# A change to a kernel

A Trainium2 kernel in raw Bass for eight cores. Each change is traced through the code before it is run; then its result is given, and at the end why.

## The inputs

From the reference program:

~~~python
D_MODEL = 1024
BATCH = 8
SEQ = 2048
DEPTH = 4
DEC_BATCH = 128
DEC_SEQ = 4
PAST_LEN = 16384
PAGE_SIZE = 128
N_MIXERS = 2
N_CONV = (DEPTH + 1) // 2
N_POOL = DEPTH // 2
CONV_W = 3
POOL_WINDOWS = (2, 4, 8, 16)
N_POOL_GROUPS = len(POOL_WINDOWS)
POOL_GROUP = D_MODEL // N_POOL_GROUPS
POOL_HIST = max(POOL_WINDOWS) - 1
D_FF = 2816
N_NORMS = 6
EPS = 1e-6
kernel_name = "macaron_conv_pool_hybrid_step"
def setup_inputs(seed: int = 0) -> dict:
    key = jax.random.key(seed)
    ks = jax.random.split(key, 14)
    f32 = jnp.float32
    nrm = lambda k, shape, sc: jax.random.normal(k, shape, f32) * sc
    return {
        "x_prompt": nrm(ks[0], (BATCH, SEQ, D_MODEL), 1.0),
        "x_sample": nrm(ks[1], (DEC_BATCH, DEC_SEQ, D_MODEL), 1.0),
        "state_conv": nrm(ks[2], (N_CONV, DEC_BATCH, CONV_W - 1, D_MODEL), 1.0),
        "state_pool": nrm(ks[3], (N_POOL, DEC_BATCH, POOL_HIST, D_MODEL), 1.0),
        "norm_gains": 1.0 + nrm(ks[4], (DEPTH, N_NORMS, D_MODEL), 0.1),
        "ffn_w_gate": nrm(ks[5], (DEPTH, 2, D_MODEL, D_FF), D_MODEL ** -0.5),
        "ffn_w_up": nrm(ks[6], (DEPTH, 2, D_MODEL, D_FF), D_MODEL ** -0.5),
        "ffn_w_down": nrm(ks[7], (DEPTH, 2, D_FF, D_MODEL), D_FF ** -0.5),
        "conv_w_in": nrm(ks[8], (N_CONV, D_MODEL, 3 * D_MODEL), D_MODEL ** -0.5),
        "conv_kernel": nrm(ks[9], (N_CONV, CONV_W, D_MODEL), CONV_W ** -0.5),
        "conv_w_out": nrm(ks[10], (N_CONV, D_MODEL, D_MODEL), D_MODEL ** -0.5),
        "pool_w_group": nrm(ks[11], (N_POOL, N_POOL_GROUPS, POOL_GROUP, POOL_GROUP), POOL_GROUP ** -0.5),
        "pool_scale": 1.0 + nrm(ks[12], (N_POOL, D_MODEL), 0.1),
    }
~~~

## The kernel

This version passes the check below. Parts that the changes do not touch are left out, as marked.

~~~python
import heapq
import numpy as np
import concourse.bass as bass
import concourse.mybir as mybir
from concourse.bass_utils import run_bass_kernel_spmd
F32 = mybir.dt.float32
BF16 = mybir.dt.bfloat16
AF = mybir.ActivationFunctionType
ALU = mybir.AluOpType
AX = mybir.AxisListType
D = 1024
NCH = 8
NFC = 22
G0 = 16
NPR = 1024
NSS = 8
NTOK = 1056
TS = 352
NTILE = 3
NPASS = 2
PAD = 16
ACW = PAD + TS
EPS = 1e-6
# ... lines 24 to 32 stand in the diff
def c_act(n, sb=False):
    return 0.172 + 0.000833 * n + (0.022 if sb else 0.0)
# ... lines 35 to 41 stand in the diff
class Sched:
    def __init__(self, nc):
        self.nc = nc
        self.ops = []
        self.lastw = {}
        self.readers = {}
        self.sem = {n: nc.alloc_semaphore("s_" + n) for n in ("pe", "act", "dve", "pool")}
# ... lines 49 to 62 left out
    def op(self, eng, fns, cost, reads=(), writes=(), vts=(), prio=0, margin=0.0, dma=None, nbytes=0,
           tbl=None, final=False, wvt=False):
        o = Op()
        o.idx = len(self.ops)
        o.eng = eng
        o.fns = fns if isinstance(fns, list) else [fns]
        o.cost = cost
        o.prio = (prio, o.idx)
        o.margin = margin
        o.tbl = tbl
        o.final = final
        o.dma = (self.dma_sem(dma), nbytes) if dma else None
        deps = {}
        def dep(d, kind):
            if d is not None and d is not o:
                if deps.get(d.idx, "war") == "war":
                    deps[d.idx] = kind
        for r in reads:
            dep(self.lastw.get(r), "raw")
        for w in writes:
            dep(self.lastw.get(w), "waw")
            for q in self.readers.get(w, ()):
                dep(q, "war")
        for r in reads:
            self.readers.setdefault(r, []).append(o)
        for w in writes:
            self.lastw[w] = o
            self.readers[w] = []
        o.valloc = []
        o.vuse = list(vts)
        for v in vts:
            if not self.vt_ops[v]:
# ... lines 95 to 101 stand in the diff
        o.ndep = len(deps)
        for d in deps:
            self.ops[d].succ.append(o)
        o.ready = 0.0
        o.end = None
        o.bank = None
        self.ops.append(o)
# ... lines 109 to 121 left out
    def deadlines(self):
# ... lines 123 to 128 left out
        for o in reversed(self.glob):
            d = due.get(o.idx, t + 50.0)
            end = d + o.cost
            for q in o.succ:
                end = min(end, late[q.idx] - (0.0 if q.eng == o.eng else LAT[o.eng]) - q.margin)
            for i in self.after.get(o.idx, ()):
                end = min(end, late[i] - LAT[o.eng])
# ... lines 136 to 151 left out
    def run(self):
# ... lines 153 to 157 left out
        self.after = {}
# ... lines 159 to 182 left out
        while done < n:
            best = None
            for e in engs:
# ... lines 186 to 191 left out
                while a:
                    pr, i = a[0]
                    o = ops[i]
                    if o.valloc:
# ... lines 196 to 199 left out
                        st = max(free[e], max(banks[b]["t"] for b in bk))
                    else:
                        st = free[e]
# ... lines 203 to 235 left out
            st, e, i, ina = best
# ... lines 237 to 351 left out
    def emit(self, streams, finals):
# ... lines 353 to 355 left out
        class FirstWait:
# ... lines 357 to 359 left out
            def __getattr__(self, name):
# ... lines 361 to 363 left out
                def g(*a, **k):
                    ins = attr(*a, **k)
                    if self._pend is not None and hasattr(ins, "_wait_ge"):
                        s_, v_ = self._pend
                        self._pend = None
                        ins._wait_ge(s_, v_)
# ... lines 370 to 380 left out
        with nc.Block() as block:
# ... lines 382 to 394 left out
            def _(h):
                replay("sp", h)
                for s, v in finals.items():
                    h.wait_ge(sem(s), v)
def build_program():
    nc = bass.Bass("TRN2", target_bir_lowering=False)
    S = Sched(nc)
    TW = NCH * TS
    x_in = nc.dram_tensor("x_in", [NPASS, NTILE, 128, TW], F32, kind="ExternalInput").ap()
    sconv = nc.dram_tensor("sconv", [2, NPASS, 128, NCH * 16], F32, kind="ExternalInput").ap()
    spool = nc.dram_tensor("spool", [2, NPASS, 128, NCH * NSS * 19], F32, kind="ExternalInput").ap()
# ... lines 406 to 410 left out
    params_d = nc.dram_tensor("params", [128, 256], F32, kind="ExternalInput").ap()
    y_o = nc.dram_tensor("y_o", [NPASS, NTILE, 128, TW], F32, kind="ExternalOutput").ap()
    cs_p = nc.dram_tensor("cs_p", [2, 128, NCH * 2], F32, kind="ExternalOutput").ap()
    cs_s = nc.dram_tensor("cs_s", [2, NPASS, 128, NCH * 16], F32, kind="ExternalOutput").ap()
    ps_p = nc.dram_tensor("ps_p", [2, 128, NCH * PAD], F32, kind="ExternalOutput").ap()
    ps_s = nc.dram_tensor("ps_s", [2, NPASS, 128, NCH * NSS * 19], F32, kind="ExternalOutput").ap()
    sb = nc.alloc_sbuf_tensor
    x = [sb(f"x{t}", [128, NCH, TS], F32) for t in range(NTILE)]
    h = [sb(f"h{t}", [128, NCH, TS], BF16) for t in range(NTILE)]
    accb = [sb(f"acc{t}", [128, NCH, ACW], F32) for t in range(NTILE + 1)]
# ... lines 421 to 427 stand in the diff
        return f, w, [("h", t, c) if own else ("sqp", c) for c in range(NCH)]
# ... lines 429 to 435 stand in the diff
    tiny = sb("tiny", [128, 1], F32)
    invc = sb("invc", [128, 4, PAD], F32)
    chist = sb("chist", [128, NCH, 16], F32)
    csamp = sb("csamp", [128, NCH, 16], F32)
    convh = sb("convh", [128, 2, NCH, 2], F32)
    poolh = sb("poolh", [128, 2, NCH, PAD], F32)
    pinit = sb("pinit", [128, 4], F32)
    tmpf = sb("tmpf", [128, 2, PAD], F32)
    wins = sb("wins", [128, 2, 64], F32)
    SCR = 2368
    scr = sb("scr", [128, SCR], F32)
# ... lines 447 to 449 left out
    SPW = NCH * NSS * 19
    winb = [scr[:, SPW + i * 368:SPW + (i + 1) * 368] for i in range(3)]
    CONV_KEYS = [("z", i, k) for i in range(3) for k in ("h", "m", "s", "sh")] + [("tb", i) for i in range(3)]
    POOL_KEYS = ["S0", "S1"] + [("win", i) for i in range(3)]
    banks = [nc.alloc_psum_tensor(f"ps{i}", [128, 512], F32) for i in range(NBANK)]
    def B(v):
        return banks[S.vbank[v]]
# ... lines 457 to 463 stand in the diff
             writes=[("x", 0, c) for c in (2 * i, 2 * i + 1)], dma=f"xs{i}", nbytes=2 * TS * 512, prio=-3)
    S.op("dve", lambda v: v.memset(ones_bf[:], 1.0), 0.2, writes=["ones"])
    S.op("dve", lambda v: v.memset(epst[:], EPS), 0.1, writes=["eps"])
    S.op("dve", lambda v: v.memset(convh[:], 0.0), 0.1, writes=[("convh", 0), ("convh", 1)])
    S.op("dve", lambda v: v.memset(poolh[:], 0.0), 0.3, writes=[("poolh", 0), ("poolh", 1)])
    for g in range(4):
        w = 2 << g
        S.op("pool", lambda v, g=g, w=w: v.memset(invc[:, g, :], 1.0 / w), 0.1, writes=[("invc", g)], prio=-3)
        for i in range(min(w - 1, 15)):
            S.op("pool", lambda v, g=g, i=i: v.memset(invc[:, g, i:i + 1], 1.0 / (i + 1)), 0.1, writes=[("invc", g)], prio=-3)
    gv = params[:, 0:192].rearrange("p (l n c) -> p l n c", l=NLAYER, n=6)
    for n in (1, 5):
# ... lines 476 to 484 stand in the diff
        st["ru"] = (u0 + n) % RG
        k = min(n, RG - u0)
        for i, u, k in ((0, u0, k), (k, 0, n - k)):
            if k:
                S.op("pool", lambda g_, i=i, u=u, k=k: g_.dma_start(out=ring[:, u:u + k, :].rearrange("p a b -> p (a b)"),
                                                                    in_=src[:, i * 256:(i + k) * 256]),
                     0.55, reads=st["behind"], writes=[("ru", u + a) for a in range(k)], dma=f"ring{st['ld'] % 28}", nbytes=k * 65536, prio=-1)
                st["ld"] += 1
# ... lines 493 to 496 left out
    def rk(units, b0, b1):
        return [("ru", u) for u in units[b0 // 2:(b1 + 1) // 2]]
    def role(a, new):
        ks = {"acc": [("acc", a, c) for c in range(NCH)] + [("ah", a)], "g0": [("g0", a, jj) for jj in range(G0)],
              "gc": [("gc", a, u, c) for u in range(2) for c in range(NCH)]}
        S.claim(ks[new], [k for r in ks if r != new for k in ks[r]])
    def piece(n, f, reads, v, vts):
        for b0 in range(0, n, PIECE):
            b1 = min(n, b0 + PIECE)
            def fo(pe, b0=b0, b1=b1):
                for b in range(b0, b1):
                    mm = f(pe, b, b == 0, b == n - 1)
# ... lines 509 to 520 stand in the diff
        def ones_mm(src, lo, hi, first, last, ks):
            def f(pe):
                for c in range(lo, hi):
                    mm = pe.matmul(B(v)[:, 0:TS], lhsT=ones_bf[:], rhs=src[:, c, :], start=(first and c == lo), stop=(last and c == hi - 1))
                return mm
            S.op("pe", f, (hi - lo) * MM, reads=["ones"] + ks, vts=[v], prio=P_STAT, margin=0.6)
        def add(dst, i0, i1, n, reads, writes):
            S.op("dve", lambda v_: v_.tensor_tensor(out=dst, in0=room[:, i0:i0 + n, :], in1=room[:, i1:i1 + n, :], op=ALU.add),
                 c_dve(n * TS), reads=reads, writes=writes, prio=P_CH, margin=0.1)
        if m == 8:
            for c0 in range(0, NCH, step):
                cs = list(range(c0, c0 + step))
# ... lines 533 to 539 stand in the diff
            add(room[:, 0:2, :], 0, 2, 2, fk(0, 4), fk(0, 2))
            srcs(range(4, 6), room[:, 2:4, :], [fk(2, 3), fk(3, 4)])
            add(room[:, 0:2, :], 0, 2, 2, fk(0, 4), fk(0, 2))
            srcs(range(6, 8), room[:, 2:4, :], [fk(2, 3), fk(3, 4)])
            if m == 2:
                add(sqs[q][:], 0, 2, 2, fk(0, 4), qk)
            else:
                add(room[:, 0:2, :], 0, 2, 2, fk(0, 4), fk(0, 2))
                add(sqs[q][:, 0:1, :], 0, 1, 1, fk(0, 2), qk)
            ones_mm(sqs[q], 0, m, True, True, qk)
        stat_finish(t, v)
    def sq_wide(t, src, key, off):
        def s(cs, out, oks):
            c0, n = cs[0], len(cs)
            S.op("act", lambda a: a.activation(out=out[:, 0:n, :], in_=src[:, c0:c0 + n, off:off + TS], func=AF.Square),
                 c_act(n * TS, True), reads=[(key, t, c) for c in cs], writes=sum(oks[0:n], []), prio=P_CH, margin=0.1)
        return s
    def bank_out(t, dc, v, gain, out, oks, sqscale=None, fin=False):
# ... lines 558 to 564 stand in the diff
        S.op("act", lambda a: a.activation(out=accb[a_][:, dc, PAD:ACW], in_=B(v)[:, 0:TS], func=AF.Copy, scale=params[:, gain:gain + 1]),
# ... lines 566 to 584 stand in the diff
        for hf in range(2):
            o = 4 * hf
            ak = [("acc", a_, o + i) for i in range(4)]
            xk = [("x", t, o + i) for i in range(4)]
            S.op("dve", lambda v, o=o: v.tensor_tensor(out=A[:, o:o + 4, PAD:ACW], in0=A[:, o:o + 4, PAD:ACW], in1=r4, op=ALU.mult),
                 c_dve(4 * TS), reads=ak + [("rr", b)], writes=ak, prio=P_CH, margin=0.1)
            S.op("dve", lambda v, o=o: v.tensor_tensor(out=x[t][:, o:o + 4, :], in0=x[t][:, o:o + 4, :],
# ... lines 592 to 598 stand in the diff
        for o, n in ((0, 3), (3, 3), (6, 2)):
            rn = bass.AP(rr[b][:].tensor, rr[b][:].offset, [list(rr[b][:].ap[0]), [0, n], [1, TS]])
            ak = [("acc", a_, o + i) for i in range(n)]
            xk = [("x", t, o + i) for i in range(n)]
            S.op("dve", lambda v, o=o, n=n, rn=rn: v.tensor_tensor(out=A[:, o:o + n, PAD:ACW], in0=A[:, o:o + n, PAD:ACW], in1=rn, op=ALU.mult),
                 c_dve(n * TS), reads=ak + [("rr", b)] + order, writes=ak, prio=P_CH)
            S.op("dve", lambda v, o=o, n=n: v.tensor_tensor(out=x[t][:, o:o + n, :], in0=x[t][:, o:o + n, :], in1=A[:, o:o + n, PAD:ACW], op=ALU.add),
                 c_dve(n * TS), reads=ak + xk, writes=xk, prio=P_CH)
            order = xk
            S.op("sp", lambda e, o=o, n=n: e.dma_start(out=y_o[p, t][:, o * TS:(o + n) * TS],
                                                       in_=x[t][:, o:o + n, :].rearrange("p a b -> p (a b)")), 0.06,
                 reads=xk, dma=f"yl{o}", nbytes=n * TS * 512, final=True)
    later = []
    def gview(t, u, jj):
        a_ = cur[t]
        if jj < G0:
            return accw[a_][:, jj * TS:(jj + 1) * TS], ("g0", a_, jj)
        return gt[u][:, jj - G0, :], ("g", u, jj - G0)
    def ffn_ab(t, u, jj, slot, k1=False):
        q = st["q"] % 3
        st["q"] += 1
        va, vb = S.vt(), S.vt()
        for v, o in ((va, 0), (vb, 8)):
            def fa(pe, v=v, o=o):
                for k in range(NCH):
                    mm = pe.matmul(B(v)[:, 0:TS], lhsT=blk(slot, o + k), rhs=h[t][:, k, :],
                                   start=(k == 0), stop=(k == NCH - 1))
                return mm
            if k1:
# ... lines 628 to 634 stand in the diff
             c_act(TS), writes=[("sa", q)], vts=[va], prio=P_EV, tbl="silu")
        gv_, gk = gview(t, u, jj)
        S.op("dve", lambda v_: v_.tensor_tensor(out=gv_, in0=B(vb)[:, 0:TS], in1=sa[q][:], op=ALU.mult),
             c_dve(TS), reads=[("sa", q)], writes=[gk], vts=[vb], prio=P_EV)
    def ffn_down(t, u, gains, wds, m, fin):
        gs = [gview(t, u, jj) for jj in range(NFC)]
        cur[t], cur[NTILE] = cur[NTILE], cur[t]
        role(cur[t], "acc")
        def half(cs, out, oks):
            for i, dc in enumerate(cs):
                v = S.vt()
                def f1(pe, b, s_, e_, v=v, dc=dc):
                    return pe.matmul(B(v)[:, 0:TS], lhsT=blk(wds[dc], b), rhs=gs[b][0], start=s_, stop=e_)
                piece(NFC, f1, lambda b0, b1, dc=dc: [g[1] for g in gs[b0:b1]] + rk(wds[dc], b0, b1), v, [v])
                bank_out(t, dc, v, gains + dc, out[:, i, :], oks[i], fin=fin)
        norm_stats(t, half, m, step=1 if fin else 4)
# ... lines 651 to 653 left out
    NWARM = 34
    def first_half():
        S.op("act", lambda a: a.activation(out=tiny[:], in_=epst[:], func=AF.Ln), 0.2, reads=["eps"], writes=["tiny"], prio=-3, tbl="lnexp")
        wv = S.vt()
        for i in range(NWARM):
            def wf(pe):
                for _ in range(4):
# ... lines 661 to 671 stand in the diff
                ffn_ab(0, 0, k, slots[k], k == 0)
            if k >= LEAD:
                ffn_ab(1, 0, k - LEAD, slots[k - LEAD], k == LEAD)
        for jj in range(G0):
            ffn_ab(2, 0, jj, slots[jj])
    def ffn(f, finish, m, first=False, extra=None):
        l, n = f // 2, 1 + 4 * (f % 2)
        if first:
            first_half()
            st["ord"] = 1
        else:
            slots = [load_ab(f, jj) for jj in range(G0)]
# ... lines 684 to 690 stand in the diff
        wds = [load_w(wd[f, dc], NFC // 2) for dc in range(NCH)]
        if extra is not None:
            extra()
        for t in range(NTILE):
            u = st["u"] % 2
            st["u"] += 1
            for jj in range(G0, NFC):
                ffn_ab(t, u, jj, slots[jj - G0])
            fin = f == 2 * NLAYER - 1 and m(t) == 8
            if fin:
                S.op("act", lambda a: a.activation(out=tiny[:], in_=epst[:], func=AF.Ln), 0.2, reads=["eps", ("sa", (st["q"] - 1) % 3)],
                     writes=["tiny"], prio=P_EV, tbl="lnexp")
            ffn_down(t, u, gcol(l, n, 0), wds, m(t), fin)
            while later:
                later.pop(0)()
            finish(t)
    def s6(ap):
        return ap.rearrange("p (s k) -> p s k", k=6)
    def s4(ap):
        return ap.rearrange("p (s k) -> p s k", k=4)
    def conv_tile(j, p, t, slots, wos, finish):
        last = p == NPASS - 1
        kcol = lambda k, c: 192 + (j * 3 + k) * 8 + c
        u = st["u"] % 2
        st["u"] += 1
        smp = t == NTILE - 1
        npr = NPR - 2 * TS if smp else TS
        W = npr + (48 if smp else 0)
        sp_ = cur[NTILE]
        def gc(c):
            return accw[sp_][:, (u * NCH + c) * TS:(u * NCH + c + 1) * TS]
        for c in range(NCH):
            iz = st["z"] % 3
            st["z"] += 1
            q = st["q"] % 3
            st["q"] += 1
# ... lines 727 to 744 left out
            if smp:
# ... lines 746 to 748 left out
                S.op("pool", lambda g_, z=z, c=c, npr=npr: g_.tensor_copy(
                    out=s6(z[:, 2 + npr:2 + npr + 48])[:, :, 0:2], in_=chist[:, c, :].rearrange("p (s k) -> p s k", k=2)),
                    0.2, reads=["chist"], writes=[("z", iz, "sh")], prio=P_EV)
                S.op("pool", lambda g_, z=z, c=c, npr=npr: g_.tensor_copy(
                    out=csamp[:, c, :].rearrange("p (s k) -> p s k", k=2), in_=s6(z[:, 2 + npr:2 + npr + 48])[:, :, 4:6]),
                    0.2, reads=zk, writes=[("csamp", c)], prio=P_EV)
            S.op("pool", lambda g_, z=z, c=c, npr=npr: g_.tensor_copy(out=convh[:, j, c, :], in_=z[:, npr:npr + 2]), 0.2,
                 reads=zk, writes=[("convh", j, c)], prio=P_EV)
            k0, k1, k2 = kcol(0, c), kcol(1, c), kcol(2, c)
            S.op("act", lambda a, z=z, t_=t_, W=W, k0=k0: a.activation(out=t_[:, 0:W], in_=z[:, 0:W], func=AF.Copy,
                                                                    scale=params[:, k0:k0 + 1]), c_act(W, True) + 0.09,
                 reads=zk + ["params"], writes=[("tb", iz)], prio=P_EV)
            for kk, off in ((k1, 1), (k2, 2)):
                S.op("dve", lambda v_, z=z, t_=t_, W=W, kk=kk, off=off: v_.scalar_tensor_tensor(
                    out=t_[:, 0:W], in0=z[:, off:off + W], scalar=params[:, kk:kk + 1], in1=t_[:, 0:W],
                    op0=ALU.mult, op1=ALU.add), c_dve(W), reads=zk + [("tb", iz)], writes=[("tb", iz)], prio=P_EV)
            S.op("dve", lambda v_, t_=t_, vb=vb, npr=npr, u=u, c=c: v_.tensor_tensor(
                out=gc(c)[:, 0:npr], in0=B(vb)[:, 0:npr], in1=t_[:, 0:npr], op=ALU.mult), c_dve(npr),
                reads=[("tb", iz)], writes=[("gc", sp_, u, c)], vts=[vb], prio=P_EV)
            if smp:
                S.op("dve", lambda v_, t_=t_, vb=vb, npr=npr, u=u, c=c: v_.tensor_tensor(
                    out=s4(gc(c)[:, npr:TS]), in0=s4(B(vb)[:, npr:TS]), in1=s6(t_[:, npr + 2:npr + 50])[:, :, 0:4], op=ALU.mult),
                    0.2, reads=[("tb", iz)], writes=[("gc", sp_, u, c)], vts=[vb], prio=P_EV)
        if smp:
            S.op("sp", lambda e: e.dma_start(out=cs_s[j, p], in_=csamp[:].rearrange("p a b -> p (a b)")), 0.06,
                 reads=[("csamp", c) for c in range(NCH)], dma="cs_s", nbytes=65536, final=True)
            if last:
                S.op("sp", lambda e: e.dma_start(out=cs_p[j], in_=convh[:, j].rearrange("p a b -> p (a b)")), 0.06,
                     reads=[("convh", j, c) for c in range(NCH)], dma="cs_p", nbytes=8192, final=True)
        def half(cs, out, oks):
            for i, dc in enumerate(cs):
                v = S.vt()
                def fw(pe, v=v, dc=dc):
                    for cc in range(NCH):
                        mm = pe.matmul(B(v)[:, 0:TS], lhsT=blk(wos[dc], cc), rhs=gc(cc),
                                       start=(cc == 0), stop=(cc == NCH - 1))
                    return mm
                gk = [("gc", sp_, u, cc) for cc in range(NCH)]
                S.op("pe", fw, NCH * MM, reads=gk + rk(wos[dc], 0, 8), vts=[v])
                bank_out(t, dc, v, gcol(2 * j, 3, dc), out[:, i, :], oks[i])
        norm_stats(t, half, M1)
        finish(t)
    def conv_mixer(l, p, finish):
# ... lines 792 to 798 stand in the diff
        role(cur[NTILE], "gc")
        for t in range(NTILE):
            conv_tile(j, p, t, slots, wos, finish)
    def pool_prep(l, p):
        j = l // 2
        S.claim(POOL_KEYS, CONV_KEYS)
        S.op("sp", lambda e: e.dma_start(out=scr[:, 0:SPW], in_=spool[j, p]), 0.06,
             writes=["S0", "S1"],
             dma="spool", nbytes=SPW * 512)
    def pool_tile(l, p, t, wpool, finish):
        j = l // 2
        last = p == NPASS - 1
        smp = t == NTILE - 1
        npr = NPR - 2 * TS if smp else TS
        a_ = cur[t]
        A = accb[a_]
        Sv = scr[:, 0:SPW].rearrange("p (a b) -> p a b", b=19)
        S.op("act", lambda a: a.activation(out=A[:, :, 0:PAD], in_=poolh[:, j], func=AF.Copy), 0.35,
             reads=[("poolh", j)], writes=[("ah", a_)], prio=P_CH)
        S.op("act", lambda a: a.activation(out=poolh[:, j], in_=A[:, :, npr:npr + PAD], func=AF.Copy), 0.35,
             reads=[("acc", a_, c) for c in range(NCH)], writes=[("poolh", j)], prio=P_CH)
        if smp:
            S.op("act", lambda a: a.activation(
                out=scr[:, 0:SPW].rearrange("p (c s k) -> p c s k", c=NCH, k=19)[:, :, :, 15:19],
                in_=A[:, :, PAD + npr:ACW].rearrange("p c (s k) -> p c s k", k=4), func=AF.Copy),
                 0.5, reads=[("acc", a_, c) for c in range(NCH)] + ["S0"], writes=["S1"], prio=P_CH)
            S.op("sp", lambda e: e.dma_start(out=ps_s[j, p], in_=scr[:, 0:SPW]), 0.06, reads=["S0", "S1"], dma="ps_s",
                 nbytes=SPW * 512, final=True)
            if last:
                S.op("sp", lambda e: e.dma_start(out=ps_p[j], in_=poolh[:, j].rearrange("p a b -> p (a b)")), 0.06,
                     reads=[("poolh", j)], dma="ps_p", nbytes=65536, final=True)
        for g in range(4):
            w = 2 << g
            if g >= 2:
                S.op("dve", lambda v_, g=g, w=w: v_.tensor_reduce(out=pinit[:, 2 * g - 4:2 * g - 2], in_=A[:, 2 * g:2 * g + 2, PAD - w:PAD],
# ... lines 834 to 847 stand in the diff
                    w2 = winb[k2_]
                    S.op("pool", lambda v_, w2=w2, c=c: v_.tensor_tensor(out=w2[:, 0:npr + 2], in0=A[:, c, PAD - 2:PAD + npr],
                                                                         in1=A[:, c, PAD - 3:PAD - 1 + npr], op=ALU.add),
                         c_pool(npr), reads=uk, writes=[("win", k2_)], prio=P_CH)
                    S.op("pool", lambda v_, w2=w2, win=win: v_.tensor_tensor(out=win[:, 0:npr], in0=w2[:, 2:2 + npr],
                                                                             in1=w2[:, 0:npr], op=ALU.add),
                         c_pool(npr), reads=[("win", k2_)], writes=[("win", k)], prio=P_CH)
                else:
# ... lines 856 to 862 stand in the diff
                    out=h[t][:, c, o0:npr], in0=win[:, o0:npr], scalar=1.0 / w, in1=A[:, c, PAD + o0:PAD + npr],
                    op0=ALU.mult, op1=ALU.subtract), c_dve(npr), reads=uk + [("win", k)], writes=[("h", t, c)],
                    prio=P_CH, margin=0.1)
                if first:
                    S.op("dve", lambda v_, win=win, g=g, c=c: v_.tensor_tensor(out=tmpf[:, c % 2, :], in0=win[:, 0:PAD], in1=invc[:, g, :], op=ALU.mult),
                         0.2, reads=[("win", k), ("invc", g)], writes=[("tmpf", c % 2)], prio=P_CH)
                    S.op("dve", lambda v_, c=c: v_.tensor_tensor(out=h[t][:, c, 0:PAD], in0=tmpf[:, c % 2, :], in1=A[:, c, PAD:2 * PAD], op=ALU.subtract),
                         0.2, reads=[("tmpf", c % 2)] + uk, writes=[("h", t, c)], prio=P_CH)
            if smp:
                a0 = scr[:, g * 2 * NSS * 19:(g + 1) * 2 * NSS * 19]
                S.op("dve", lambda v_, g=g, w=w, a0=a0: v_.tensor_reduce(
                    out=wins[:, g % 2, :].rearrange("p (a b) -> p a b", b=4), in_=win_view(a0, w), axis=AX.X, op=ALU.add),
# ... lines 875 to 880 stand in the diff
                        reads=[("wins", g % 2), "S0", "S1"], writes=[("h", t, c)], prio=P_CH)
        def half(cs, out, oks):
            for i, dc in enumerate(cs):
                v = S.vt()
                g = dc // 2
                def fp(pe, v=v, dc=dc, g=g):
                    for cc in range(2):
                        o_ = (g * 2 + cc) * 2 + dc % 2
                        mm = pe.matmul(B(v)[:, 0:TS], lhsT=blk(wpool, o_), rhs=h[t][:, 2 * g + cc, :], start=(cc == 0), stop=(cc == 1))
# ... lines 890 to 897 stand in the diff
        return bass.AP(base.tensor, base.offset, [list(base.ap[0]), [19, 2 * NSS], [1, 4], [1, w]])
    def load_x(p, t, eng, parts, behind=(), prio=-2):
        n = NCH // parts
        for i in range(parts):
            S.op(eng, lambda e, i=i: e.dma_start(out=x[t][:, n * i:n * i + n, :].rearrange("p a b -> p (a b)"),
                                                 in_=x_in[p, t][:, n * i * TS:(i + 1) * n * TS]), 0.55 if eng == "pool" else 0.06, reads=behind,
                 writes=[("x", t, c) for c in range(n * i, n * i + n)], dma=f"x{eng}{t}{i}", nbytes=n * TS * 512, prio=(prio if behind else -1) if eng == "pool" else 0)
    def store_y(p, t):
        for hf in range(2):
            S.op("sp", lambda e, hf=hf: e.dma_start(out=y_o[p, t][:, hf * 4 * TS:(hf + 1) * 4 * TS],
                                                    in_=x[t][:, 4 * hf:4 * hf + 4, :].rearrange("p a b -> p (a b)")), 0.06,
                 reads=[("x", t, c) for c in range(4 * hf, 4 * hf + 4)], dma=f"y{t}{hf}", nbytes=4 * TS * 512, final=True)
    for p in range(NPASS):
        for l in range(NLAYER):
            conv = l % 2 == 0
            if not conv:
                pool_prep(l, p)
# ... lines 915 to 926 stand in the diff
                    return
                postnorm(t)
                if l + 1 < NLAYER:
                    prenorm(l + 1, 0, t, M1)
                else:
                    store_y(p, t)
# ... lines 933 to 939 stand in the diff
                conv_mixer(l, p, fin2)
            last = p == NPASS - 1 and l == NLAYER - 1
            ffn(2 * l + 1, fin3, lambda t, last=last: 8 if last and t == NTILE - 1 else M1)
    S.plan(PLAN)
    S.finish()
    nc._sched = S
# ... lines 946 to 966 left out
def make_inputs(x_prompt, x_sample, state_conv, state_pool, norm_gains, ffn_w_gate, ffn_w_up, ffn_w_down,
# ... lines 968 to 971 left out
    shared["params"] = build_params(f(norm_gains), f(conv_kernel), f(pool_scale))
    in_maps = []
    for i in range(N_CORES):
        xin = np.empty((NPASS, NTILE, 128, NCH, TS), np.float32)
        sc = np.empty((2, NPASS, 128, NCH, NSS, 2), np.float32)
        sp = np.zeros((2, NPASS, 128, NCH, NSS, 19), np.float32)
        for p in range(NPASS):
            b0 = i * 16 + p * NSS
            tok = np.concatenate([x_prompt[i, p * NPR:(p + 1) * NPR], x_sample[b0:b0 + NSS].reshape(NSS * 4, D)], 0)
# ... lines 981 to 1014 left out
~~~

## The check

Each version is built for the chip and then run in the instruction-level simulator with its race detector on. The run must end, and the outputs must be finite and agree with the reference within bounds. A version can fail by a data race, a semaphore race, a deadlock, NaN or inf, wrong values, a read of memory that it has not written, or a refusal by the build. The simulator fills memory that was never written with NaN and refuses most reads of bytes that still belong to an earlier tile.

## Change 1, to the kernel above

~~~diff
--- before.py
+++ after.py
@@ -24,9 +24,12 @@
 N_CORES = 8
 PLAN = 4
 PIECE = 11
-M1, MP1, MP2, MP3, MP4 = 1, 8, 8, 8, 1
+M1 = 1
+MP = ((1, 8, 1), (1, 8, 1), (1, 8, 8), (1, 1, 8))
+WIDE = ((0, 1, 0), (0, 0, 0))
+COPY = (1, 0, 0)
 NLAYER = 4
-RG = 150
+RG = 149
 NBANK = 8
 LAT = {"pe": 0.22, "act": 0.10, "dve": 0.10, "pool": 0.12, "sp": 0.05}
 MM = 0.1490
@@ -35,7 +38,7 @@
 def c_dve(n):
     return 0.150 + 0.001042 * n
 def c_pool(n):
-    return 0.190 + 0.00217 * n
+    return 0.200 + 0.0023 * n
 class Op:
     __slots__ = ("eng", "fns", "cost", "prio", "deps", "succ", "ndep", "ready", "end", "dma", "valloc",
                  "vuse", "bank", "margin", "tbl", "tok", "final", "idx", "clock", "deps0", "key")
@@ -95,7 +98,8 @@
                 o.valloc.append(v)
             else:
                 for q in self.vt_ops[v]:
-                    dep(q, "raw" if q.eng == "pe" or wvt else "war")
+                    if wvt or q.eng == "pe":
+                        dep(q, "raw")
             self.vt_ops[v].append(o)
         o.deps = deps
         o.succ = []
@@ -421,7 +425,7 @@
     accw = [a[:].rearrange("p a b -> p (a b)").bitcast(BF16) for a in accb]
     cur = list(range(NTILE)) + [NTILE]
     sqp = sb("sqp", [128, 4, TS], F32)
-    sqs = [sb(f"sqs{i}", [128, 2, TS], BF16) for i in range(2)]
+    sqs = [sb(f"sqs{i}", [128, 1, TS], BF16) for i in range(3)]
     def sq_room(t, own):
         f = h[t][:].rearrange("p a b -> p (a b)").bitcast(F32).rearrange("p (a b) -> p a b", b=TS) if own else sqp[:]
         w = h[t][:] if own else sqp[:].rearrange("p a b -> p (a b)").bitcast(BF16).rearrange("p (a b) -> p a b", b=TS)
@@ -429,7 +433,7 @@
     gt = [sb(f"gt{i}", [128, NFC - G0, TS], BF16) for i in range(2)]
     ring = sb("ring", [128, RG, 256], BF16)
     sa = [sb(f"sa{i}", [128, TS], F32) for i in range(3)]
-    rr = [sb(f"rr{i}", [128, TS], F32) for i in range(2)]
+    rr = [sb(f"rr{i}", [128, TS], F32) for i in range(NTILE)]
     params = sb("params_sb", [128, 272], F32)
     ones_bf = sb("ones_bf", [128, 128], BF16)
     epst = sb("epst", [128, 1], F32)
@@ -457,7 +461,7 @@
     def gcol(l, n, c):
         return (l * 6 + n) * 8 + c
     P_STAT, P_EV, P_CH = -2, 0, 1
-    S.op("sp", lambda e: e.dma_start(out=params[:, 0:256], in_=params_d), 0.43, writes=["params0"], dma="params", nbytes=131072)
+    S.op("sp", lambda e: e.dma_start(out=params[:, 0:256], in_=params_d), 0.43, writes=["params0"], dma="params", nbytes=131072, prio=-4)
     for i in range(4):
         S.op("sp", lambda e, i=i: e.dma_start(out=x[0][:, 2 * i:2 * i + 2, :].rearrange("p a b -> p (a b)"),
                                               in_=x_in[0, 0][:, 2 * i * TS:(2 * i + 2) * TS]), 0.43,
@@ -476,9 +480,11 @@
         S.op("dve", lambda v, n=n: v.tensor_scalar(out=gv[:, :, n, :], in0=gv[:, :, n, :], scalar1=0.5, scalar2=None, op0=ALU.mult),
              0.2, reads=["params0"], writes=["params"])
     for j in range(2):
+        S.op("dve", lambda v, j=j: v.tensor_scalar(out=params[:, 240 + j * 8:242 + j * 8], in0=params[:, 240 + j * 8:242 + j * 8], scalar1=0.5,
+                                                   scalar2=None, op0=ALU.mult), 0.1, reads=["params0"], writes=["params"])
         S.op("dve", lambda v, j=j: v.tensor_tensor(out=params[:, 256 + j * 8:264 + j * 8], in0=params[:, 240 + j * 8:248 + j * 8],
-                                                   in1=gv[:, 2 * j + 1, 3, :], op=ALU.mult), 0.2, reads=["params0"], writes=["params"])
-    st = {"ru": 0, "ld": 0, "q": 0, "u": 0, "z": 0, "w": 0, "sqs": 0, "behind": [("x", 0, 2)], "ord": 1}
+                                                   in1=gv[:, 2 * j + 1, 3, :], op=ALU.mult), 0.2, reads=["params", "params0"], writes=["params"])
+    st = {"ru": 0, "ld": 0, "q": 0, "u": 0, "z": 0, "w": 0, "sqs": 0, "behind": [("invc", g) for g in range(4)], "ord": 1}
     def load_w(src, n):
         u0 = st["ru"]
         units = [(u0 + i) % RG for i in range(n)]
@@ -509,12 +515,12 @@
                 return mm
             S.op("pe", fo, (b1 - b0) * MM, reads=reads(b0, b1), vts=[v])
     def stat_finish(t, v):
-        b = t % 2
+        b = t
         S.op("act", [lambda a: a.activation(out=B(v)[:, 0:TS], in_=B(v)[:, 0:TS], func=AF.Ln, scale=1.0 / D, bias=epst[:, 0:1]),
                      lambda a: a.activation(out=rr[b][:], in_=B(v)[:, 0:TS], func=AF.Exp, scale=-0.5)],
              2 * c_act(TS) + 0.15, reads=["eps"], writes=[("rr", b)], vts=[v], prio=P_CH, margin=0.2, tbl="lnexp", wvt=True)
     def norm_stats(t, srcs, m, own=True, step=4):
-        b = t % 2
+        b = t
         v = S.vt(stat=True)
         room, room8, keys = sq_room(t, own)
         fk = lambda lo, hi: keys[2 * lo:2 * hi]
@@ -533,7 +539,7 @@
                 srcs(cs, room8[:, c0:c0 + step, :], [[keys[c]] for c in cs])
                 ones_mm(room8, c0, c0 + step, c0 == 0, c0 + step == NCH, [keys[c] for c in cs])
         else:
-            q = st["sqs"] % 2
+            q = st["sqs"] % 3
             st["sqs"] += 1
             qk = [("sqs", q)]
             srcs(range(4), room, [fk(i, i + 1) for i in range(4)])
@@ -558,7 +564,8 @@
         sc = dict(scale=params[:, sqscale:sqscale + 1]) if sqscale is not None else {}
         a_ = cur[t]
         if fin:
-            S.op("act", lambda a: a.activation(out=out, in_=B(v)[:, 0:TS], func=AF.Square), c_act(TS), writes=oks, vts=[v], prio=P_EV)
+            S.op("act", lambda a: a.activation(out=out, in_=B(v)[:, 0:TS], func=AF.Square, **sc), c_act(TS) + (0.09 if sc else 0.0),
+                 reads=["params"] if sc else [], writes=oks, vts=[v], prio=P_EV)
             S.op("dve", lambda d: d.tensor_scalar(out=accb[a_][:, dc, PAD:ACW], in0=B(v)[:, 0:TS], scalar1=params[:, gain:gain + 1], scalar2=None,
                                                   op0=ALU.mult), c_dve(TS), reads=["params"], writes=[("acc", a_, dc)], vts=[v], prio=P_EV)
             return
@@ -566,19 +573,31 @@
              c_act(TS) + 0.09, reads=["params"], writes=[("acc", a_, dc)], vts=[v], prio=P_EV)
         S.op("act", lambda a: a.activation(out=out, in_=B(v)[:, 0:TS], func=AF.Square, **sc),
              c_act(TS) + (0.09 if sc else 0.0), reads=["params"], writes=oks, vts=[v], prio=P_EV)
-    def prenorm(l, n, t, m, to_u=False, step=4):
-        b = t % 2
+    def prenorm(l, n, t, m, to_u=False, step=4, wide=False):
+        b = t
         norm_stats(t, sq_wide(t, x[t], "x", 0), m, step=step)
         a_ = cur[t]
+        if wide:
+            for c in range(NCH):
+                g = gcol(l, n, c)
+                S.op("act", lambda a, c=c, g=g: a.activation(out=accb[a_][:, c, PAD:ACW], in_=x[t][:, c, :], func=AF.Copy, scale=params[:, g:g + 1]),
+                     c_act(TS, True) + 0.07, reads=["params", ("x", t, c)], writes=[("acc", a_, c)], prio=P_CH, margin=0.1)
+            r4 = bass.AP(rr[b][:].tensor, rr[b][:].offset, [list(rr[b][:].ap[0]), [0, 4], [1, TS]])
+            for o in (0, 4):
+                dst = accb[a_][:, o:o + 4, PAD:ACW] if to_u else h[t][:, o:o + 4, :]
+                S.op("dve", lambda v, o=o, dst=dst: v.tensor_tensor(out=dst, in0=accb[a_][:, o:o + 4, PAD:ACW], in1=r4, op=ALU.mult),
+                     c_dve(4 * TS), reads=[("acc", a_, c) for c in range(o, o + 4)] + [("rr", b)],
+                     writes=[("acc", a_, c) if to_u else ("h", t, c) for c in range(o, o + 4)], prio=P_CH, margin=0.1)
+            return
         for c in range(NCH):
             g = gcol(l, n, c)
             dst = accb[a_][:, c, PAD:ACW] if to_u else h[t][:, c, :]
             S.op("dve", lambda v, c=c, g=g, dst=dst: v.scalar_tensor_tensor(
                 out=dst, in0=x[t][:, c, :], scalar=params[:, g:g + 1], in1=rr[b][:], op0=ALU.mult, op1=ALU.mult),
-                c_dve(TS) + 0.02, reads=[("x", t, c), ("rr", b), "params"], writes=[("acc", a_, c) if to_u else ("h", t, c)],
+                c_dve(TS) + (0.18 if to_u else 0.06), reads=[("x", t, c), ("rr", b), "params"], writes=[("acc", a_, c) if to_u else ("h", t, c)],
                 prio=P_CH, margin=0.1)
     def postnorm(t):
-        b = t % 2
+        b = t
         a_ = cur[t]
         A = accb[a_]
         r4 = bass.AP(rr[b][:].tensor, rr[b][:].offset, [list(rr[b][:].ap[0]), [0, 4], [1, TS]])
@@ -592,7 +611,7 @@
                                                        in1=A[:, o:o + 4, PAD:ACW], op=ALU.add),
                  c_dve(4 * TS), reads=ak + xk, writes=xk, prio=P_CH, margin=0.1)
     def last_out(p, t):
-        b = t % 2
+        b = t
         a_ = cur[t]
         A = accb[a_]
         order = []
@@ -628,7 +647,7 @@
                 for k in range(NCH):
                     S.op("pe", lambda pe, v=v, o=o, k=k: pe.matmul(B(v)[:, 0:TS], lhsT=blk(slot, o + k), rhs=h[t][:, k, :],
                                                                    start=(k == 0), stop=(k == NCH - 1)),
-                         MM, reads=[("h", t, k)] + rk(slot, o + k, o + k + 1), vts=[v])
+                         MM, reads=[("h", t, k)] + rk(slot, o + k, o + k + 1), writes=["main_order"] if st["ord"] else [], vts=[v])
                 continue
             S.op("pe", fa, NCH * MM, reads=[("h", t, k) for k in range(NCH)] + rk(slot, o, o + 8), writes=["main_order"] if st["ord"] else [], vts=[v])
         S.op("act", lambda a: a.activation(out=sa[q][:], in_=B(va)[:, 0:TS], func=AF.Silu),
@@ -661,11 +680,11 @@
                     mm = pe.matmul(B(wv)[:, 0:128], lhsT=ones_bf[:], rhs=ones_bf[:], start=True, stop=True)
                 return mm
             S.op("pe", wf, 0.36, reads=["ones"], vts=[wv], prio=20)
-        load_x(0, 1, "pool", 4, [("x", 0, 2)])
+        load_x(0, 1, "pool", 2, st["behind"])
         slots = [load_w(wab[0, 0][:, 0:1024], 4) + load_w(wab[0, 0][:, 1024:2048], 4)] + [load_ab(0, jj) for jj in range(1, G0)]
-        load_x(0, 2, "pool", 2, [("x", 0, 2)], -1)
+        load_x(0, 2, "pool", 2, st["behind"], -1)
         prenorm(0, 0, 0, 8, step=2)
-        prenorm(0, 0, 1, 8, step=2)
+        prenorm(0, 0, 1, 8, step=4)
         prenorm(0, 0, 2, M1)
         for k in range(G0 + LEAD):
             if k < G0:
@@ -684,7 +703,7 @@
             for t in range(NTILE):
                 role(cur[t], "g0")
                 for jj in range(G0):
-                    ffn_ab(t, 0, jj, slots[jj])
+                    ffn_ab(t, 0, jj, slots[jj], jj == 0 and f % 2 == 1)
                 while later:
                     later.pop(0)()
         slots = [load_ab(f, jj) for jj in range(G0, NFC)]
@@ -792,7 +811,7 @@
         j = l // 2
         last = p == NPASS - 1
         S.claim(CONV_KEYS, POOL_KEYS)
-        S.op("sp", lambda e: e.dma_start(out=chist[:].rearrange("p a b -> p (a b)"), in_=sconv[j, p]), 0.06,
+        S.op("sp", lambda e: e.dma_start(out=chist[:].rearrange("p a b -> p (a b)"), in_=sconv[j, p]), 0.06, reads=[("x", 1, 7)] if p == j == 0 else [],
              writes=["chist"], dma="chist", nbytes=65536)
         slots = [load_w(wci[j, c], 12) for c in range(NCH)]
         wos = [load_w(wco[j, dc], 4) for dc in range(NCH)]
@@ -834,14 +853,20 @@
                                                                  axis=AX.X, op=ALU.add), 0.2,
                      reads=[("ah", a_)], writes=[("pinit", g)], prio=P_CH)
             for c in (2 * g, 2 * g + 1):
-                k = st["w"] % 3
-                st["w"] += 1
-                win = winb[k]
+                if g:
+                    k = st["w"] % 3
+                    st["w"] += 1
+                    win = winb[k]
                 uk = [("acc", a_, c), ("ah", a_)]
                 if g == 0:
-                    S.op("pool", lambda v_, win=win, c=c: v_.tensor_tensor(out=win[:, 0:npr], in0=A[:, c, PAD:PAD + npr],
-                                                                           in1=A[:, c, PAD - 1:PAD - 1 + npr], op=ALU.add),
-                         c_pool(npr), reads=uk, writes=[("win", k)], prio=P_CH)
+                    S.op("pool", lambda v_, c=c: v_.tensor_tensor(out=h[t][:, c, 0:npr], in0=A[:, c, PAD - 1:PAD - 1 + npr],
+                                                                  in1=A[:, c, PAD:PAD + npr], op=ALU.subtract),
+                         c_pool(npr), reads=uk, writes=[("h", t, c)], prio=P_CH)
+                    if p == 0 and t == 0:
+                        S.op("pool", lambda v_, c=c: v_.tensor_tensor(out=h[t][:, c, 0:1], in0=A[:, c, PAD:PAD + 1],
+                                                                      in1=A[:, c, PAD:PAD + 1], op=ALU.subtract),
+                             0.2, reads=uk, writes=[("h", t, c)], prio=P_CH)
+                    continue
                 elif g == 1:
                     k2_ = st["w"] % 3
                     st["w"] += 1
@@ -856,7 +881,7 @@
                     S.op("dve", lambda v_, win=win, c=c, w=w: v_.tensor_tensor_scan(
                         out=win[:, 0:npr], data0=A[:, c, PAD:PAD + npr], data1=A[:, c, PAD - w:PAD - w + npr],
                         initial=pinit[:, c - 4:c - 3], op0=ALU.add, op1=ALU.subtract),
-                        0.15 + 0.0021 * npr, reads=uk + [("pinit", g)], writes=[("win", k)], prio=P_CH)
+                        0.15 + 0.0024 * npr, reads=uk + [("pinit", g)], writes=[("win", k)], prio=P_CH)
                 first = p == 0 and t == 0
                 o0 = PAD if first else 0
                 S.op("dve", lambda v_, win=win, c=c, w=w, o0=o0: v_.scalar_tensor_tensor(
@@ -875,6 +900,12 @@
                     0.15 + 0.00105 * 64 * w, reads=["S0", "S1"], writes=[("wins", g % 2)], prio=P_CH)
                 for cc in range(2):
                     c = 2 * g + cc
+                    if g == 0:
+                        S.op("dve", lambda v_, w=w, c=c, cc=cc: v_.scalar_tensor_tensor(
+                            out=s4(h[t][:, c, npr:TS]), in0=Sv[:, c * NSS:(c + 1) * NSS, 15:19], scalar=-2.0,
+                            in1=s4(wins[:, 0, cc * 32:cc * 32 + 32]), op0=ALU.mult, op1=ALU.add), 0.2,
+                            reads=[("wins", 0), "S0", "S1"], writes=[("h", t, c)], prio=P_CH)
+                        continue
                     S.op("dve", lambda v_, g=g, w=w, c=c, cc=cc: v_.scalar_tensor_tensor(
                         out=s4(h[t][:, c, npr:TS]), in0=s4(wins[:, g % 2, cc * 32:cc * 32 + 32]), scalar=1.0 / w,
                         in1=Sv[:, c * NSS:(c + 1) * NSS, 15:19], op0=ALU.mult, op1=ALU.subtract), 0.2,
@@ -890,8 +921,8 @@
                     return mm
                 hk = [("h", t, 2 * g), ("h", t, 2 * g + 1)]
                 S.op("pe", fp, 2 * MM, reads=hk + rk(wpool, g * 4, g * 4 + 4), writes=["pool_order"], vts=[v], prio=P_STAT, margin=0.6)
-                bank_out(t, dc, v, 256 + j * 8 + dc, out[:, i, :], oks[i], 240 + j * 8 + dc)
-        norm_stats(t, half, MP3, own=False)
+                bank_out(t, dc, v, 256 + j * 8 + dc, out[:, i, :], oks[i], 240 + j * 8 + dc, fin=COPY[t])
+        norm_stats(t, half, MP[2][t], own=False)
         finish(t)
     def win_view(a0, w):
         base = a0[:, 15 - w + 1:15 - w + 2]
@@ -915,12 +946,12 @@
             wpool = []
             def fin1(t, l=l, p=p, conv=conv, wpool=wpool):
                 postnorm(t)
-                prenorm(l, 2, t, M1 if conv else MP2, to_u=not conv)
+                prenorm(l, 2, t, M1 if conv else MP[1][t], to_u=not conv, wide=not conv and WIDE[0][t])
                 if not conv:
                     pool_tile(l, p, t, wpool, fin2)
             def fin2(t, l=l, conv=conv):
                 postnorm(t)
-                prenorm(l, 4, t, M1 if conv else MP4)
+                prenorm(l, 4, t, M1 if conv else MP[3][t], wide=not conv and WIDE[1][t])
             def fin3(t, l=l, p=p):
                 if p == NPASS - 1 and l == NLAYER - 1 and t == NTILE - 1:
                     last_out(p, t)
@@ -933,7 +964,7 @@
                     if p + 1 < NPASS:
                         load_x(p + 1, t, "sp", 2)
                         later.append(lambda t=t: prenorm(0, 0, t, M1))
-            ffn(2 * l, fin1, lambda t, conv=conv: M1 if conv else MP1, p == 0 and l == 0,
+            ffn(2 * l, fin1, lambda t, conv=conv: M1 if conv else MP[0][t], p == 0 and l == 0,
                 None if conv else lambda l=l, wpool=wpool: wpool.extend(load_w(wpl[l // 2], 8)))
             st["behind"] = []
             if conv:
~~~

### Trace

**Step 1, the hunks in order.**
- Constants: `MP`, `WIDE` and `COPY` tables replace MP1..MP4. RG goes from 150 to 149, and the `c_pool` cost changes.
- `op`: a bank user now depends on earlier users of its vt only if they are PE or it is `wvt`.
- `sqs`: three of [128,1,TS]. `rr`: three.
- Params DMA priority -4. Columns 240:242 and 248:250 are halved. `behind` is now the four invc keys.
- `b = t` in five places, and `q` mod 3 for sqs.
- `bank_out` fin: optional scale on Square.
- `prenorm`: `wide` branch.
- `ffn_ab` k1: `main_order` added, and also used for odd f at jj 0.
- `first_half`: x1 in two loads, step 4.
- chist load: reads ("x",1,7) at p = j = 0.
- Pool group 0: the difference goes straight into h on Pool. Samples use scalar -2.
- Pool `half`: `fin=COPY[t]`, `MP[2][t]`. fin1, fin2 and ffn take their m from the tables.

**Step 2, space.** Bytes per partition: x 33792, h 16896, acc 47104, sqp 5632, sqs 2112, gt 8448, ring 76288, sa 4224, rr 4224, params 1088, ones 256, epst and tiny 8, invc 256, chist 512, csamp 512, convh 128, poolh 1024, pinit 16, tmpf 128, wins 512, scr 9472. The sum is 212632. Rounding the three tiny tensors up to 32 bytes adds 72, giving 212704. The limit is about 212,800, so about 100 remain. The change adds 192 (+1408 -704 -512). It fits on the printed allocations; lines 447 to 449 are not visible.

**Step 3, ring of 149.** Can a load traced early be overwritten before its use is traced? A pool layer's ffn holds 6·8 = 48 units, then 8·11 = 88, then wpool 8: 144 in all. Conv holds 96+32 = 128, and the first half 16·8 = 128. All are below 149. A wrap at u0 = 147 with n = 4 gives k = 2, then two units from 0, with the keys matching.

**Step 4, sqs and m.** Every m in use is 1 or 8. `add(sqs[q][:], 0, 2, 2, ...)` needs m == 2, which never occurs. m == 1 writes `sqs[q][:, 0:1, :]` and `ones_mm(sqs[q], 0, 1)` reads it. For pool t = 0,1 the room is `sqp` as four fp32 rows, and each fk pair names the two bf16 keys of one row. At t = 2, eight bf16 rows cover the same bytes under the same keys.

**Step 5, rr.** Writer `stat_finish` and readers `prenorm`, `postnorm` and `last_out` all use b = t under key ("rr", t). t is at most 2 and there are three buffers.

**Step 6, group 0 arithmetic.** Old h = (prev+cur)/2 - cur = (prev-cur)/2. New h = prev-cur, twice that. Output channels dc 0,1 read only group 0 (g = dc // 2). Their scales are 240+8j+{0,1}, exactly the halved slice 240+8j:242+8j. The product into 256+8j now lists "params" as a read, so it follows the halving, and n = 3 is not among the halved gains (1,5). Both the Square scale and the gain carry the half once. Samples: -2·cur + (prev+cur) = prev-cur. The first token at p = t = 0 divides by one, so the old value is 0; the new op writes A-A = 0 in column 0. Position 1 has count 2 and needs no correction.

**Step 7, group 0 ordering.** The two Pool writes to h overlap at column 0. Both carry ("h",t,c), so the scheduler records waw. Each Q7 core rewrites only its own partitions, and a core takes its shares in sequence. Reads of A name acc and ah, including column PAD-1 from the poolh copy. For smp npr = 320, so Pool writes 0:320 and DVE writes 320:352. `continue` leaves before `win` would be read unbound. Operands are SBUF on Pool, no PSUM.

**Step 8, wide.** Only (pool, t = 1, to_u) takes it. ACT writes acc c from x; two DVE ops then multiply in place by r4, reading those acc keys and rr. The value is x·gain·r as before. Columns 0:PAD are untouched and belong to "ah". In-place output matches its input element for element.

**Step 9, PE order and loads.** k1 reads `rk(slot, o+k, o+k+1)`: b = 1 gives units[0:1], b = 15 gives units[7:8]. Added `main_order` writes are made in trace order, and all are PE, so no cycle arises. `behind` names invc keys written by Pool memsets already traced; x1 gets channels 0:4 and 4:8. The chist load's extra read points to an earlier traced write, so the graph stays acyclic. Each group still starts once in its own bank.

**Step 10, dropped bank dependencies.** Which pairs lose an edge? Two ACT readers in the normal `bank_out` remain in the strict FIFO of ACT. A PE op after a reader of one vt: none printed. `stat_finish` keeps its edges through `wvt`. The fin path is different: ACT runs Square on `B(v)[:, 0:TS]` while DVE runs tensor_scalar on the same columns, now both waiting only for PE. This occurs at pool t = 0 for dc 0..7, and in the last tile. Neither writes the bank, so no value can differ by order. Yet the Trainium skill's PSUM page says two engines reading one bank and quadrant at once raise PSUM_COLLISION, reads against reads included. On the chip that is a real hazard.

**Step 11, does step 10 decide the check?** A memory race detector looks for an access pair with a write. Here both accesses read finished matmul data, so only an explicit read-read bank check would object. Reuse of the bank must wait for both readers; that code (lines 203 to 351) is left out. `vuse` lists the vt for every user, so the information is present.

**Step 12, weighing.** Values, keys, ring and space all close. The riskiest new access is the DVE tensor_scalar on a bank that ACT is squaring; `dep(q, "raw")` on PE orders both after the only writer. The forecast is a pass, with a PSUM bank conflict as the main alternative.

Verdict before the run: it passes the check (chance of passing: 62 in 100).

### Result

The version failed with a data race.

~~~text
PsumBankConflict: PSUM bank conflict (core 0): Activation READ(ps3) and the earlier DVE READ(ps3) both use PSUM bank 3, partitions 0-31, and nothing orders them: the earlier instruction is DVE instruction #569 and engine Activation is only synchronized with DVE instructions through #555.
Prior Instruction I-34250 : DVE TensorScalarPtr wait:S[s_pe]>=740 out=[dt.float32@acc1_set+752:[[2944, 128], [1, 352]]] in=[dt.float32@ps3_set:[[512, 128], [1, 352]], dt.float32@params_sb_set+258:[[272, 128], [1, 1]]] op0=AluOpType.mult reverse0=False op1=AluOpType.bypass reverse1=False apply_transpose=False is_tensor_scalar_addr=False is_scalar_tensor_tensor=False is_tensor_tensor_scan=False negate_second_output=False  update:S[s_dve]++1
Current Instruction I-30238 : ACT Activation wait:S[s_pe]>=740 out=[dt.float32@sqp_set+704:[[1408, 128], [1, 352]]] in=[dt.float32@ps3_set:[[512, 128], [1, 352]], 0, dt.float32@params_sb_set+242:[[272, 128], [1, 1]], 0] func=ActivationFunctionType.Square  update:S[s_act]++1
~~~

## Trying a fix

Step 10 already found this fault: with the edge gone, ACT's Square into `sqp` and DVE's TensorScalarPtr #569 both read ps3 after only `s_pe`>=740, while ACT is synchronized with DVE only through #555. The filter in `op` must keep edges between different engines.

~~~diff
--- before.py
+++ after.py
@@ -99,5 +99,5 @@
             else:
                 for q in self.vt_ops[v]:
-                    if wvt or q.eng == "pe":
+                    if wvt or q.eng == "pe" or q.eng != o.eng:
                         dep(q, "raw")
             self.vt_ops[v].append(o)
~~~

The Square and the `tensor_scalar` of one bank now have an edge in trace order, at pool tile 0 and in the last tile alike. Edges between two non-PE users on one engine stay dropped, as the change intended. All edges point to earlier operations, so no cycle arises, and no space is added. The schedule moves, and a fault beyond instruction #569, in later pool tiles or left-out bank reuse, may have been hidden; that is the main doubt. Chance of passing: 82 in 100.

The patched version passed the check.

The pass confirms that the cross-engine edge removes the reported conflict and uncovers no second fault in the simulator; the patched version was not run on a chip. The patch cures the fault. It gives up the overlap of the two reads and keeps same-engine pairs free, a part no run tested alone. A key written by both operations of the `fin` branch in `bank_out` would order them there too.

## Why change 1 failed

The deciding rule is that two engines must not use one PSUM bank and quadrant with nothing ordering them, even when both only read. It comes from the message and agrees with the Trainium skill's PSUM page. There such reads raise `PSUM_COLLISION` and colliding readers mostly get wrong data, so a chip would be harmed if the reads overlapped (not run). Before the change, the "war" arm of `dep` in `op` would have ordered two such readers; at pool tile 0 both were then ACT operations, and `fin=COPY[t]` put one of them on DVE.

The trace in hindsight. The forecast before the first run was wrong, though step 10 found the exact pair and even cited the read-against-read rule.

Step 11 then assumed that the detector "looks for an access pair with a write". Nothing printed supports that. The check's list of failures names a data race without saying that one access must be a write, and the result reports a PSUM bank conflict between two reads as a data race. Step 12 repeated the error by resting on the PE edge, which orders each reader after the matmul but not the readers against each other.

Step 10's second site, the last tile through `ffn_down` with `fin` true, lost the same edge. The message does not name it, and the patched version covers it too, because the edge is made in `op` for every user of a bank. Step 4 is wrong on one point that did not decide the run: `MP[2]` is `(1, 8, 8)`, so pool tile 1 also takes m = 8 and uses the eight bf16 rows, and only tile 0 uses the four fp32 rows. The byte total of 212632 and the ring count of 144 hold on recount.

To carry over. When a change drops dependency edges between users of a PSUM bank, list every pair on different engines that uses the same bank and quadrant, two readers included, and require that each pair stays ordered, by an edge or through a chain of edges. A shared wait on the matmul does not order the readers against each other.
